# A change to a kernel

A Trainium2 kernel in raw Bass. Each change is traced through the code before it is run; then its result is given, and at the end why.

## The inputs

From the reference program:

~~~python
D_MODEL = 1024
BATCH = 1
SEQ = 512
DEPTH = 2
CHUNK = 64
N_MIXERS = 4
GROUP_WIDTH = D_MODEL // N_MIXERS
MIX_WIDTH = N_MIXERS * GROUP_WIDTH
GM_HEADS = 4
GM_HEAD_DIM = GROUP_WIDTH // GM_HEADS
GM_BLOCK = 128
MLA_HEADS = 4
MLA_NOPE_DIM = 64
MLA_ROPE_DIM = 32
MLA_QK_DIM = MLA_NOPE_DIM + MLA_ROPE_DIM
MLA_V_DIM = GROUP_WIDTH // MLA_HEADS
MLA_Q_RANK = 192
MLA_KV_RANK = 128
ROPE_THETA = 10000.0
ATTN_BLOCK = 128
S5_GROUP = 16
S5_GROUPS = GROUP_WIDTH // S5_GROUP
S5_STATE = 64
S5_DT_MIN = 1e-3
S5_DT_MAX = 1e-1
HG_HEADS = 4
HG_DK = GROUP_WIDTH // HG_HEADS
HG_DV = GROUP_WIDTH // HG_HEADS
D_FF = 2816
CONV_W = 3
DN_ALPHA = (2 * DEPTH) ** 0.25
DN_BETA = (8 * DEPTH) ** -0.25
ADA_SCALE = 0.25
IN_SIZES = (GROUP_WIDTH, GROUP_WIDTH, MLA_Q_RANK, MLA_KV_RANK, MLA_ROPE_DIM,
            GROUP_WIDTH, GROUP_WIDTH, GROUP_WIDTH, GROUP_WIDTH, GROUP_WIDTH)
IN_COLS = sum(IN_SIZES)
IN_SPLITS = tuple(sum(IN_SIZES[:i + 1]) for i in range(len(IN_SIZES) - 1))
~~~

The reference program's inputs, by name, type and shape:

~~~text
x: float32 [1, 512, 1024]
c: float32 [1, 1024]
ln_in_g: float32 [1024]
ln_in_b: float32 [1024]
hg_lb_logits: float32 [2, 256]
w_ada: float32 [2, 1024, 6144]
b_ada: float32 [2, 6144]
w_in: float32 [2, 1024, 2144]
gm_ln_g: float32 [2, 256]
gm_ln_b: float32 [2, 256]
gm_ws: float32 [2, 4, 128, 128]
gm_bs: float32 [2, 4, 128]
mla_q_norm: float32 [2, 192]
mla_kv_norm: float32 [2, 128]
mla_w_uq: float32 [2, 192, 384]
mla_w_ukv: float32 [2, 128, 512]
s5_a_re: float32 [2, 16, 64]
s5_a_im: float32 [2, 16, 64]
s5_b_re: float32 [2, 16, 64, 16]
s5_b_im: float32 [2, 16, 64, 16]
s5_c_re: float32 [2, 16, 16, 64]
s5_c_im: float32 [2, 16, 16, 64]
s5_d: float32 [2, 256]
s5_log_step: float32 [2, 16]
s5_w_glu: float32 [2, 256, 256]
s5_b_glu: float32 [2, 256]
hg_norm_g: float32 [2, 256]
merge_g: float32 [2, 1024]
w_out: float32 [2, 1024, 1024]
ln1_g: float32 [2, 1024]
ln1_b: float32 [2, 1024]
w_up: float32 [2, 1024, 5632]
conv_w: float32 [2, 3, 5632]
conv_b: float32 [2, 5632]
w_down: float32 [2, 2816, 1024]
ln2_g: float32 [2, 1024]
ln2_b: float32 [2, 1024]
~~~

## The kernel

This version passes the check below. Parts that the changes do not touch are left out, as marked.

~~~python
from contextlib import ExitStack
import concourse.bass as bass
from concourse import mybir
F32 = mybir.dt.float32
F32R = mybir.dt.float32r
I32 = mybir.dt.int32
ALU = mybir.AluOpType
ACT = mybir.ActivationFunctionType
AX_X = mybir.AxisListType.X
P = 128
D = 1024
T = 512
L = 2
KD = D // P
NB = T // P
CHUNK = 64
NCH = T // CHUNK
GW = 256
CT = GW // P
# ... lines 20 to 24 left out
HEADS = 4
HD = 64
ST = 8
SC = 8
# ... lines 29 to 39 left out
(U0, U1, F0, F1, Q0, Q1, I0, I1, G0, G1, CKV, CQ0, CQ1, AV0, AV1, AU0, AU1) = range(17)
NPROJ = 17
WIN = [CQ0, CQ1, CKV, F0, F1, U0, U1, Q0, Q1, I0, I1, G0, G1, AV0, AV1, AU0, AU1]
AT = {j: p for p, j in enumerate(WIN)}
# ... lines 44 to 46 left out
RING = 4
AHEAD = RING - 1
SLOT = KD * P
NCHUNK = len(ORDER)
def slot(l, n):
    return (l * NCHUNK + n) % RING
def landings(l, n):
    return 16 * ((l * NCHUNK + n) // RING + 1)
FIRST_OUT, FIRST_UP, FIRST_DOWN = POS[("out", 0)], POS[("up", 0)], POS[("down", 0)]
NSPLIT = NCHUNK - FIRST_OUT
SCRATCH = 24064
MOD_L = 48
# ... lines 59 to 64 left out
ARING = 2
assert MOD_BODY * (L + 1) == L * MOD_L and MOD_PRE + MOD_MIX == 5 * KD and MOD_FFN + MOD_LAG < 3 * KF
def mods_after(l, n):
    if l == 0 and n in MOD_AT:
        return range(*MOD_AT[n])
    i = n - (FIRST_UP + 4)
    if l == 0 and 0 <= i < MOD_FFN:
# ... lines 72 to 77 stand in the diff
      ("s5_are", CT * 64), ("s5_aim", CT * 64), ("s5_ls", CT * 64), ("s5_bre", CT * 64), ("s5_bim", CT * 64),
      ("s5_cre", ST * 16), ("s5_cim", ST * 16), ("s5_sre", ST), ("s5_sim", ST), ("s5_sls", ST),
      ("s5_d", CT), ("w_glu", CT * GW), ("b_glu", CT), ("hg_lb", CT * L), ("hg_sel", CT * L), ("hg_g", CT),
# ... lines 81 to 85 left out
def offsets(pack):
    at, o = {}, 0
    for name, n in pack:
        at[name] = (o, n)
# ... lines 90 to 95 left out
def trunk(nc, x, consts, c_row, par_a, par_b, w_ada, w_in, w_out, w_up, w_down, out):
    ctx = ExitStack()
    with ctx:
        def sb(name, shape, dt=F32):
            return ctx.enter_context(nc.sbuf_tensor(name, shape, dt))
        banks = [ctx.enter_context(nc.psum_tensor(f"bank{i}", [P, T], F32)) for i in range(8)]
# ... lines 102 to 106 left out
        hm, hm_r = twins("hm", [P, KD, T])
        ym, ym_r = twins("ym", [P, KD, T])
        ring, ring_r = twins("ring", [P, RING, SLOT])
# ... lines 110 to 116 left out
        g1p = sb("g1p", [P, KD])
        g2p = sb("g2p", [P, KD])
        ga = sb("ga", [P, 2, KD])
        gh = sb("gh", [P, 2, 2, KD])
        st = sb("st", [P, 64])
# ... lines 122 to 127 stand in the diff
            a = taken[0] if at is None else at
            if at is None:
                taken[0] += n
            assert a + n <= SCRATCH, a + n
            return scr[:, a:a + n]
        def tiles(ap, n, w=T):
            return ap.rearrange("p (n w) -> p n w", w=w)
# ... lines 135 to 140 left out
        kt0 = taken[0]
# ... lines 142 to 147 left out
        kc = tiles(carve(CT * T), CT)
# ... lines 149 to 152 left out
        ee = tiles(carve(CT * T), CT)
        sbd0 = taken[0]
        sbd = tiles(carve(CT * NCH * HD), CT * NCH, HD)
# ... lines 156 to 159 left out
        cs0 = taken[0]
        cos_t = carve(T)
        sin_t = carve(T)
        pin0 = taken[0]
# ... lines 164 to 169 stand in the diff
        pp = tiles(carve(2 * T, 0), 2)
        ptt = carve(T, 2 * T)
# ... lines 172 to 177 stand in the diff
        aps = carve(3 * 2 * P, bp0).rearrange("p (a r w) -> p a r w", a=3, r=2)
        pw = carve(SC * 2 * P, qh0).rearrange("p (e c r s) -> p e c r s", e=SC, c=CT, r=2)
# ... lines 180 to 188 left out
        ys, gate = pin, bp
# ... lines 190 to 192 left out
        yh = tiles(scr_r[:, 0:KD * T], KD)
        wh0 = KF * T
        wh = tiles(scr_r[:, wh0:wh0 + RING * SLOT], RING, SLOT)
# ... lines 196 to 205 left out
        def sems(*names):
            return {n: ctx.enter_context(nc.semaphore(n)) for n in names}
        ada_in = [ctx.enter_context(nc.semaphore(f"ada_in{i}")) for i in range(ARING)]
        landed = [ctx.enter_context(nc.semaphore(f"landed{i}")) for i in range(RING)]
        S = {
# ... lines 211 to 215 left out
            **sems("s5_dt", "s5_arg", "s5_trig", "s5_apow", "s5_pow", "s5_cap", "s5_mag", "s5_turn", "s5_tab", "s5_zero",
                   "s5_ud", "s5_us", "s5_wd", "s5_wv", "s5_wtmm", "s5_wt", "s5_kmm", "s5_k", "s5_kd", "s5_toe",
                   "s5_v", "s5_pin", "s5_bp", "s5_pout", "s5_h", "s5_ymm", "s5_yev", "s5_yt",
                   "s5_y", "s5_gelu", "s5_glu", "s5_gate", "s5_done"),
# ... lines 220 to 229 stand in the diff
        def inner(k):
# ... lines 231 to 234 left out
        def p_a(name, a=0, n=None):
            o, w = PA_AT[name]
            return pa[:, o + a:o + (w if n is None else a + n)]
# ... lines 238 to 240 left out
        def c_f(name, a=0, n=None):
            o, w = CF_AT[name]
            return cf[:, o + a:o + (w if n is None else a + n)]
        mag = p_a("s5_are", 0, T)
        ident = c_f("ident")
        ones = c_f("ones")
# ... lines 247 to 251 left out
            def post(self, ins):
                self.n += 1
                ins.then_inc(self.s, 1)
                return ins
            def settle(self):
                self.eng.wait_ge(self.s, self.n)
            def link(self, ins):
                self.post(ins)
                self.settle()
# ... lines 261 to 332 left out
        def _(pe):
            mm = nc.tensor.matmul
            def chunk(l, n):
# ... lines 336 to 351 stand in the diff
                return mm(dst, st[:, col:col + 1].to_broadcast([P, rows]), ident, start=True, stop=True)
            def norm_stats(n):
                for name, a, col in (("ln_sumx", 0, 64), ("ln_sumq", 1, 68)):
                    pe.wait_ge(S[name], n)
                    for b in range(NB):
                        last = mm(banks[7][:, col + b:col + b + 1], acc[:, a, b * P:(b + 1) * P], ones[:, 0:1],
                                  start=True, stop=True)
                last.then_inc(S["ln_stat"], 1)
                def keep_awake(count):
                    for _ in range(count):
                        mm(banks[6][:, :].rearrange("p (o t) -> p o t", t=P), ones, ident.rearrange("p (o t) -> p o t", o=1).to_broadcast([P, NB, P]), start=True, stop=True)
                keep_awake(1)
                for r in range(2):
                    pe.wait_ge(S["ln_rstd"], (n - 1) * 2 + (r + 1))
                    for b in range(NB):
                        last = spread(banks[r][:, b * P:(b + 1) * P], 12 + 4 * r + b, P)
                    last.then_inc(S["ln_bcast"], 1)
                keep_awake(2)
# ... lines 370 to 380 left out
            for l in range(L):
# ... lines 382 to 402 left out
                def level(step):
                    lv, c = step // 2, step % 2
                    if lv < len(LEVELS):
                        pe.wait_ge(S["hg_lqk"], l * (2 * len(LEVELS)) + step + 1)
                    if step == 0:
                        pe.wait_ge(S["hg_ktok"], l + 1)
                    elif step == 1:
                        pe.wait_ge(S["hg_s"], l * CT + CT)
                    else:
                        pe.wait_ge(S["hg_lcp"], l * 14 + step)
                    if step == 5:
                        pe.wait_ge(S["s5_y"], l * CT + CT)
                    for b in range(NB):
                        cols = slice(b * P, (b + 1) * P)
                        for hp in range(2):
                            rows = slice(64 * hp, 64 * hp + 64)
                            left = ee[rows, c, cols] if lv < len(LEVELS) else kc[rows, c, cols]
                            right = ee[rows, c, cols] if lv < len(LEVELS) else qt[rows, c, cols]
                            last = mm(banks[6 + hp][:, cols], left, right, start=True, stop=True)
                    last.then_inc(S["hg_lmm"], 1)
# ... lines 423 to 575 left out
                pe.wait_ge(S["r_sq"], l + 1)
                row_stats(ke, 2, QH, 72, ones[0:QH, 0:1])
                row_stats(qe[:, 0:1, :], 1, P, 76, ones[:, 0:1]).then_inc(S["r_stat"], 1)
# ... lines 579 to 585 stand in the diff
                last.then_inc(S["r_bcast"], 1)
# ... lines 587 to 658 left out
                project(AT[AU0], 1)
                level(9)
# ... lines 661 to 735 stand in the diff
                up = l * NSPLIT + (FIRST_UP - FIRST_OUT)
                pe.wait_ge(S["w_lo"], up + 2)
                pe.wait_ge(S["up_conv"], l * (2 * KF) + 2)
                pair = [parts(l, FIRST_UP + r) for r in range(2)]
                for k in range(KD):
                    pe.wait_ge(S["h_lo_odd" if k % 2 else "h_lo"], l * (KD // 2) + k // 2 + 1)
                    for r, (w_hi, w_lo) in enumerate(pair):
                        first, last = thrice(banks[2 + r][:, :], w_hi[:, k, :], w_lo[:, k, :], ym_r[:, k, :],
# ... lines 744 to 748 left out
                for m in range(2, 2 * KF):
                    w_hi, w_lo = parts(l, FIRST_UP + m)
# ... lines 751 to 785 left out
        def _(v):
# ... lines 787 to 827 left out
            def residual(done, n, m, bank, gain):
                v.wait_ge(S["resid_mm"], done * KD + n + 1)
                V.scalar_tensor_tensor(xa[:, m, :], bank, gain[:, m:m + 1], xa[:, m, :], ALU.mult, ALU.add)\
                    .then_inc(S["resid"], 1)
            def sum_x(done, n, order):
# ... lines 833 to 835 left out
                ins = V.tensor_tensor(acc[:, 0, :], xa[:, order[0], :] if n == 1 else acc[:, 0, :], xa[:, order[n], :],
# ... lines 837 to 841 left out
            def modulation(f, dst):
                w = early[f]
                v.wait_ge(early_in[f // 2], 32)
                V.scalar_tensor_tensor(w, w, 1.0, silu_c[:, :], ALU.mult, ALU.mult, accum_out=dst).then_inc(S["ada_used"], 1)
            def modulation_body(i):
                slot = i % ARING
# ... lines 848 to 859 stand in the diff
            V.memset(small[:, 90:91], 0.0).then_inc(S["mixers_done"], 1)
            V.memset(small[:, 91:92], 0.0).then_inc(S["layer_done"], 1)
# ... lines 862 to 873 left out
            for l in range(L):
# ... lines 875 to 882 left out
                for j in range(L):
                    ins = V.tensor_tensor(small[:, 46 + 2 * j:48 + 2 * j], lg[:, :, j], small[:, 44:46], ALU.subtract)
# ... lines 885 to 946 left out
                def chan_square(i):
                    a = aps[:, i, :, :]
                    ch.post(V.tensor_tensor(wsp[:, 0:2 * P].rearrange("p (r w) -> p r w", r=2), a, a, ALU.mult))
                    ch.post(V.scalar_tensor_tensor(aps[:, i + 1, 1, :], a[:, 0, :], 2.0, a[:, 1, :], ALU.mult, ALU.mult))
# ... lines 951 to 961 stand in the diff
# ... lines 962 to 967 left out
                    ins = V.tensor_tensor(pw[:, k:2 * k, :, 1, :], m[0][:, :, :, 1, :], m[1][:, :, :, 0, :], ALU.add)
                    if i < 2:
                        ch.link(ins)
                        chan_square(i)
                        if i == 0:
# ... lines 973 to 979 stand in the diff
                ch.settle()
                V.scalar_tensor_tensor(ckv[:, 0, :], ckv[:, 0, :], p_a("kv_norm"), banks[3][:, :], ALU.mult, ALU.mult)\
                    .then_inc(S["r_used"], 1)
# ... lines 983 to 1074 left out
                def level(s):
                    if s + 1 < 12:
                        operand(s + 1)
                    take(s)
                    if s + 2 < 12:
                        exponent(s + 2)
# ... lines 1081 to 1207 left out
                level(8)
# ... lines 1209 to 1215 stand in the diff
                for b in range(NB):
                    ch.post(V.bn_stats(bn[:, b, :], avt[:, b, :]))
                ch.settle()
                for b in range(NB):
# ... lines 1220 to 1241 stand in the diff
                                ALU.mult).then_inc(S["ln_par"], 1)
                ch.link(V.tensor_tensor(g1p[:, :], mods[:, l * MOD_L + 16:l * MOD_L + 24],
# ... lines 1244 to 1286 stand in the diff
                    v.wait_ge(S["h_hi"], l * KD + (k + 1))
# ... lines 1288 to 1295 left out
                for i in range(NP2):
                    o = PB_AT["conv_w"][0]
                    for r in range(4):
                        m = i * 4 + r
                        v.wait_ge(S["up_tap"], l * (2 * KF) + i * 4 + r + 1)
                        dst, bank = cv[:, r, :], banks[2 + r]
# ... lines 1302 to 1333 left out
        def _(a):
            A = nc.scalar.activation
            ch = Chain(a, S["act_chain"])
            def norm_square(before, n, k):
                if before is not None:
                    a.wait_ge(S["resid"], before + (n + 1))
                A(hm[:, k, :], xa[:, k, :], ACT.Square).then_inc(S["ln_sq"], 1)
# ... lines 1341 to 1359 left out
            A(acc[:, 0, :], banks[4][:, :], ACT.Identity).then_inc(S["ln_sumx"], 1)
            a.wait_ge(S["ln_accq"], 1)
            A(acc[:, 1, :], banks[5][:, :], ACT.Identity).then_inc(S["ln_sumq"], 1)
            norm(1)
# ... lines 1364 to 1371 stand in the diff
                a.wait_ge(S["ada_used"], MOD_PRE)
                if l == 0:
                    a.wait_ge(S["const_rest"], 16)
                    A(c_f("rope_s")[QK:P, :], c_f("rope_s")[NOPE:QK, :], ACT.Identity).then_inc(S["q_tab"], 1)
# ... lines 1376 to 1450 left out
                a.wait_ge(S["proj_out"], l * NPROJ + AT[CKV] + 1)
                A(qe[:, 0, :], ckv[:, 0, :], ACT.Square).then_inc(S["r_sq"], 1)
                a.wait_ge(S["s5_turn"], l + 1)
# ... lines 1454 to 1460 stand in the diff
                a.wait_ge(S["hg_f"], l * CT + CT)
# ... lines 1462 to 1532 left out
                a.wait_ge(S["proj_out"], l * NPROJ + AT[AV1] + 1)
                A(avt[:, :, :], avt[:, :, :], ACT.Gelu_apprx_tanh).then_inc(S["gm_act"], 1)
                evict(AT[AU0])
# ... lines 1536 to 1575 stand in the diff
                for k in range(KD):
# ... lines 1577 to 1581 left out
                for i in range(NP2):
                    for r in range(4):
# ... lines 1584 to 1586 left out
                        A(cv[:, r, :], banks[2 + r][:, :], ACT.Identity, scale=pb[:, bass.ds(m * 3 + (o + 2), 1)],
                          bias=pb[:, bass.ds(m + ob, 1)]).then_inc(S["up_tap"], 1)
# ... lines 1589 to 1609 left out
        @block.gpsimd
# ... lines 1611 to 1616 stand in the diff
                    g.wait_ge(S["ln_sq"], norms * KD + n + 1)
                    ins = G.tensor_tensor(acc[:, 1, :], hm[:, order[0], :] if n == 1 else acc[:, 1, :], hm[:, order[n], :],
# ... lines 1619 to 1633 left out
            for l in range(L):
# ... lines 1635 to 1695 left out
                for r in range(2):
                    g.wait_ge(S["s5_pout"], 2 * l + r + 1)
                    G.memset(grid(hh[:, r, :])[:, :, 0:1], 0.0)
                    G.tensor_tensor(grid(hh[:, r, :])[:, :, 1:NSC], grid(pout[:, 0, :])[:, :, 0:NSC - 1],
# ... lines 1700 to 1712 stand in the diff
                        if m == KD - 1:
# ... lines 1714 to 1732 left out
    def chunks(w, nk=KD):
# ... lines 1734 to 1737 left out
    at = np.cumsum((0,) + sizes)
# ... lines 1739 to 1747 left out
    wide = lambda v: np.broadcast_to(v.reshape(L, 1, -1), (L, P, v.reshape(L, -1).shape[1]))
# ... lines 1749 to 1788 left out
    head = np.stack([p // 64 == g for g in range(2)], 1).astype(float)
# ... lines 1790 to 1799 left out
    const.update(b_ada=cols(a["b_ada"].reshape(-1)), lng=cols(a["ln_in_g"]), lnb=cols(a["ln_in_b"]))
# ... lines 1801 to 1820 left out
~~~

## The check

Each version is built for the chip and then run in the instruction-level simulator with its race detector on. The run must end, and the outputs must be finite and agree with the reference within bounds. A version can fail by a data race, a semaphore race, a deadlock, NaN or inf, wrong values, a read of memory that it has not written, or a refusal by the build. The simulator fills memory that was never written with NaN and refuses most reads of bytes that still belong to an earlier tile. The race detector takes semaphore waits and drains, with what follows from them, as order. Queue order serves between TensorE's matmuls and transposes, except in the row-tile case below; on another engine it does not order a compute instruction's write after an earlier compute instruction's read, whatever the distance. It also counts as data races, when nothing orders them, two engines on one PSUM bank and 32-partition quadrant, reads included; two matmuls from different row tiles of one tiling mode into one bank and quadrant; and two Pool instructions in which different Q7 cores both read or both write the same 16 partitions, the cores being counted from each operand's start partition. A wait on an engine's compute instruction covers its earlier compute instructions. Most reads of SBUF or PSUM bytes last written under another tensor's name are refused, padding included.

## Change 1, to the kernel above

~~~diff
--- before.py
+++ after.py
@@ -72,6 +72,13 @@
         return range(MOD_MIX + i, MOD_MIX + i + 1)
     return range(0)
 DOWN_DONE = [KD - 1] + list(range(KD - 1))
+TAIL_NORMS = ["g1", "g2", "hg", "g0", "g3"]
+NTAIL = len(TAIL_NORMS)
+TAIL_AT = {name: i + 1 for i, name in enumerate(TAIL_NORMS)}
+RSTD_AT = {1: 48, 2: 52, 0: 60, 3: 40}
+OUT_K = [2, 3, 4, 5, 0, 1, 6, 7]
+OUT_BANK = [2, 5, 4, 0]
+OUT_WIDE = 3
 TAIL = 4
 PA = [("gm_g", GW), ("gm_b", GW), ("gm_ws", HEADS * P), ("gm_bs", CT * P),
       ("q_norm", 2), ("kv_norm", 1), ("w_uq", 2 * HEADS * QK), ("w_uqs", 2 * HEADS * ROPE), ("w_ukv", 2 * GW),
@@ -122,6 +129,7 @@
         sa = sb("sa", [P, 160])
         sx = sb("sx", [P, 88])
         small = sb("small", [P, 96])
+        neg_half = sb("neg_half", [P, 16])
         scr, scr_r = twins("scr", [P, SCRATCH])
         taken = [0]
         def carve(n, at=None):
@@ -164,6 +172,7 @@
         pin = tiles(carve(2 * T), 2)
         bp0 = taken[0]
         bp = tiles(carve(2 * T), 2)
+        wm = tiles(scr_r[:, kt0:kt0 + RING * SLOT], RING, SLOT)
         bc = ym[:, 0:2, :]
         ke = ym[:, 6:8, :]
         wuc = ym[:, 2:4, :].rearrange("p k (h m) -> p k h m", m=P)
@@ -172,6 +181,7 @@
         us = carve(NG * NSC, kro0).rearrange("p (g c) -> p g c", c=NSC)
         ketok = tiles(carve(CT * T, sg0), CT)
         avt = tiles(carve(NB * GW, cs0), NB, GW)
+        gmo = tiles(carve(CT * T, cs0), CT)
         acc = bp
         wsp = carve(12 * P, att0)
         qtmp = att
@@ -220,10 +230,11 @@
             **sems("hg_lb", "hg_lbe", "hg_sig"),
             **sems("hg_f", "hg_lnf", "hg_arg", "hg_exp", "hg_ke", "hg_ktr", "hg_ktok", "hg_u", "hg_s", "hg_zero",
                    "hg_larg", "hg_lexp", "hg_lqk", "hg_lmm", "hg_lcp", "hg_omm", "hg_osq", "hg_done"),
-            **sems("r_sq", "m_sq", "r_stat", "r_var", "r_sd", "r_rstd", "r_bcast", "r_used"),
+            **sems("r_sq", "m_sq", "m_add", "r_stat", "r_var", "r_sd", "r_rstd", "r_bcast", "r_used",
+                   "t_stat", "t_var", "t_rstd", "t_bcast"),
             **sems("q_mm", "q_out", "k_mm", "k_out", "v_mm", "v_out", "sc_mm", "sc_max", "sc_exp", "sc_norm", "pt_mm", "pt_out",
                    "pv_mm", "pv_out", "q_par", "q_tab", "sc_rows"),
-            **sems("gm_act", "gm_var", "gm_sd", "gm_vn", "gm_mm", "gm_done"),
+            **sems("gm_act", "gm_var", "gm_sd", "gm_vn", "gm_mm", "gm_out", "gm_done"),
             **sems("up_mm", "up_tap", "up_mid", "up_conv", "up_silu", "up_h"),
             **sems("w_hi", "w_lo", "y_out", "y_hi", "y_lo", "h_hi", "h_lo", "h_lo_odd", "f_hi", "f_lo", "down_mm"),
         }
@@ -336,16 +347,17 @@
                 pe.wait_ge(landed[slot(l, n)], landings(l, n))
                 return ring[:, slot(l, n), :].rearrange("p (k m) -> p k m", m=P)
             def parts(l, n):
-                return [a[:, slot(l, n), :].rearrange("p (k m) -> p k m", m=P) for a in (wh, ring_r)]
+                high = wm if n < FIRST_UP else wh
+                return [a[:, slot(l, n), :].rearrange("p (k m) -> p k m", m=P) for a in (high, ring_r)]
             def thrice(dst, w_hi, w_lo, x_hi, x_lo, start, stop):
                 first = mm(dst, w_hi, x_hi, start=start, stop=False)
                 mm(dst, w_lo, x_hi, start=False, stop=False)
                 return first, mm(dst, w_hi, x_lo, start=False, stop=stop)
-            def row_stats(src, nk, rows, col, rhs):
+            def row_stats(src, nk, rows, col, rhs, bank=7):
                 w = rhs.shape[-1]
                 for b in range(NB):
                     for k in range(nk):
-                        last = mm(banks[7][:, col + w * b:col + w * (b + 1)], src[0:rows, k, b * P:(b + 1) * P],
+                        last = mm(banks[bank][:, col + w * b:col + w * (b + 1)], src[0:rows, k, b * P:(b + 1) * P],
                                   rhs, start=(k == 0), stop=(k == nk - 1))
                 return last
             def spread(dst, col, rows):
@@ -579,7 +591,7 @@
                 project(AT[F0], 2)
                 project(AT[F1], 0)
                 project(AT[F1], 1)
-                pe.wait_ge(S["r_rstd"], l * 3 + 1)
+                pe.wait_ge(S["r_rstd"], l + 1)
                 for r in range(2):
                     for b in range(NB):
                         last = spread(banks[2 + r][:, b * P:(b + 1) * P], 40 + 4 * r + b, P)
@@ -661,75 +673,133 @@
                 project(AT[AU0], 2)
                 level(10)
                 attend(18)
-                project(AT[AU1], 0)
-                level(11)
-                project(AT[AU1], 1)
-                level(12)
-                project(AT[AU1], 2)
-                level(13)
-                pe.wait_ge(S["pv_out"], l * 16 + 16)
-                pe.wait_ge(S["hg_lcp"], l * 14 + 14)
-                for c in range(CT):
+                def glu():
+                    pe.wait_ge(S["s5_gelu"], l * CT + CT)
+                    pe.wait_ge(S["pv_out"], l * 16 + 16)
+                    wg = p_a("w_glu").rearrange("p (k n) -> p k n", n=GW)
+                    for m in range(CT):
+                        for k in range(CT):
+                            last = mm(banks[4 + m][:, :], wg[:, k, m * P:(m + 1) * P], ys[:, k, :], start=(k == 0),
+                                      stop=(k == CT - 1))
+                    last.then_inc(S["s5_glu"], 1)
+                def gate_tokens():
+                    pe.wait_ge(S["gm_vn"], l + 1)
+                    pe.wait_ge(S["pv_out"], l * 16 + 16)
+                    wsT = p_a("gm_ws").rearrange("p (h i) -> p h i", i=P)
+                    for c in range(CT):
+                        for b in range(NB):
+                            for hp in range(2):
+                                h = 2 * c + hp
+                                last = mm(banks[2 + c][64 * hp:64 * hp + 64, b * P:(b + 1) * P],
+                                          avt[:, b, h * HD:(h + 1) * HD], wsT[:, h, :], start=True, stop=True)
+                    last.then_inc(S["gm_mm"], 1)
+                def join(c):
+                    if c == 0:
+                        pe.wait_ge(S["hg_lcp"], l * 14 + 13)
+                        pe.wait_ge(S["proj_out"], l * NPROJ + AT[AU0] + 1)
+                    else:
+                        pe.wait_ge(S["hg_lcp"], l * 14 + 14)
+                        pe.wait_ge(S["proj_out"], l * NPROJ + NPROJ)
                     halves = [slice(64 * hp, 64 * hp + 64) for hp in range(2)]
                     for n in range(1, NCH):
                         for rows in halves:
-                            mm(banks[4 + c][rows, n * 64:(n + 1) * 64], sbd[rows, c * NCH + n, :],
+                            mm(banks[1 - c][rows, n * 64:(n + 1) * 64], sbd[rows, c * NCH + n, :],
                                qe[rows, c, n * 64:(n + 1) * 64], start=(n == 1), stop=False, skip_group_check=True)
                     for b in range(NB):
                         for hp, rows in enumerate(halves):
                             h = 2 * c + hp
-                            last = mm(banks[4 + c][rows, b * P:(b + 1) * P],
+                            last = mm(banks[1 - c][rows, b * P:(b + 1) * P],
                                       vtok[:, b, h * HD:(h + 1) * HD], att[:, h, b * P:(b + 1) * P],
                                       start=False, stop=True, skip_group_check=True)
-                last.then_inc(S["hg_omm"], 1)
-                pe.wait_ge(S["gm_vn"], l + 1)
-                wsT = p_a("gm_ws").rearrange("p (h i) -> p h i", i=P)
-                for c in range(CT):
-                    for hp in range(2):
+                    last.then_inc(S["hg_omm"], 1)
+                def heads_stats(c):
+                    pe.wait_ge(S["hg_osq"], l * CT + c + 1)
+                    pe.wait_ge(S["s5_gate"], l + 1)
+                    last = row_stats(ee[:, c:c + 1, :], 1, P, 80 + 2 * NB * c, c_f("head"), 5)
+                    if c == CT - 1:
+                        last.then_inc(S["t_stat"], 1)
+                def heads_spread():
+                    pe.wait_ge(S["t_rstd"], l * NTAIL + TAIL_AT["hg"])
+                    pe.wait_ge(S["gm_out"], l + 1)
+                    for c in range(CT):
                         for b in range(NB):
-                            h = 2 * c + hp
-                            last = mm(banks[2 + c][64 * hp:64 * hp + 64, b * P:(b + 1) * P],
-                                      avt[:, b, h * HD:(h + 1) * HD], wsT[:, h, :], start=True, stop=True)
-                last.then_inc(S["gm_mm"], 1)
-                pe.wait_ge(S["s5_gelu"], l * CT + CT)
-                pe.wait_ge(S["proj_out"], l * NPROJ + NPROJ)
-                wg = p_a("w_glu").rearrange("p (k n) -> p k n", n=GW)
-                for m in range(CT):
-                    for k in range(CT):
-                        last = mm(banks[m][:, :], wg[:, k, m * P:(m + 1) * P], ys[:, k, :], start=(k == 0),
-                                  stop=(k == CT - 1))
-                last.then_inc(S["s5_glu"], 1)
-                pe.wait_ge(S["hg_osq"], l + 1)
-                for c in range(CT):
-                    last = row_stats(ee[:, c:c + 1, :], 1, P, 80 + 2 * NB * c, c_f("head"))
-                last.then_inc(S["r_stat"], 1)
-                pe.wait_ge(S["r_rstd"], l * 3 + 2)
-                pe.wait_ge(S["s5_gate"], l + 1)
-                for h in range(HEADS):
+                            for hp in range(2):
+                                last = spread(banks[(6, 3)[c]][64 * hp:64 * hp + 64, b * P:(b + 1) * P],
+                                              24 + 8 * c + 2 * b + hp, 64)
+                    last.then_inc(S["t_bcast"], 1)
+                def group_stats(g, n):
+                    if g == 3:
+                        pe.wait_ge(S["m_sq"], l * KD + KD)
+                    else:
+                        pe.wait_ge(S["m_add"], l * 3 + n)
+                    row_stats(hm[:, 2 * g:2 * g + (2 if g == 3 else 1), :], 2 if g == 3 else 1, P, 96 + NB * g, ones[:, 0:1],
+                              6 if g == 2 else 7).then_inc(S["t_stat"], 1)
+                def group_spread(g, bank):
+                    pe.wait_ge(S["t_rstd"], l * NTAIL + TAIL_AT[f"g{g}"])
+                    if g == 1:
+                        pe.wait_ge(S["gm_out"], l + 1)
+                    elif g == 2:
+                        pe.wait_ge(S["s5_gate"], l + 1)
+                    else:
+                        pe.wait_ge(S["hg_done"], l * CT + CT)
                     for b in range(NB):
-                        last = spread(banks[h // 2][64 * (h % 2):64 * (h % 2) + 64, b * P:(b + 1) * P],
-                                      24 + 8 * (h // 2) + 2 * b + h % 2, 64)
-                    last.then_inc(S["r_bcast"], 1)
-                for n, g in enumerate((1, 0, 2, 3)):
-                    pe.wait_ge(S["m_sq"], l * 8 + (2 * n + 2))
-                    last = row_stats(hm[:, 2 * g:2 * g + 2, :], 2, P, 96 + NB * g, ones[:, 0:1])
-                last.then_inc(S["r_stat"], 1)
-                pe.wait_ge(S["r_rstd"], l * 3 + 3)
-                for g in range(4):
-                    for b in range(NB):
-                        last = spread(banks[g][:, b * P:(b + 1) * P], 24 + 4 * g + b, P)
-                    last.then_inc(S["r_bcast"], 1)
+                        last = spread(banks[bank][:, b * P:(b + 1) * P], RSTD_AT[g] + b, P)
+                    last.then_inc(S["t_bcast"], 1)
+                project(AT[AU1], 0)
+                level(11)
+                glu()
+                project(AT[AU1], 1)
+                level(12)
+                project(AT[AU1], 2)
+                gate_tokens()
+                level(13)
+                join(0)
+                join(1)
+                group_stats(1, 1)
+                group_stats(2, 2)
+                heads_stats(0)
+                heads_stats(1)
+                group_spread(1, 2)
+                group_spread(2, 4)
+                heads_spread()
+                group_stats(0, 3)
+                wide = [parts(l, FIRST_OUT + m) for m in range(OUT_WIDE)]
+                def out_slice(n):
+                    k = OUT_K[n]
+                    pe.wait_ge(S["y_lo"], l * KD + n + 1)
+                    for m, (w_hi, w_lo) in enumerate(wide):
+                        if n == 0:
+                            pe.wait_ge(S["w_lo"], l * NSPLIT + (m + 1))
+                            if m == 2:
+                                pe.wait_ge(S["y_out"], l * KD + 4)
+                        first, last = thrice(banks[OUT_BANK[m]][:, :], w_hi[:, k, :], w_lo[:, k, :], yh[:, k, :],
+                                             ym_r[:, k, :], n == 0, False)
+                        if n == 0 and m == 0:
+                            first.then_inc(S["chunk_used"], 1)
+                out_slice(0)
+                out_slice(1)
+                group_spread(0, 6)
+                out_slice(2)
+                out_slice(3)
+                group_stats(3, 0)
+                out_slice(4)
+                group_spread(3, 3)
+                out_slice(5)
                 for m in range(KD):
                     w_hi, w_lo = parts(l, FIRST_OUT + m)
                     pe.wait_ge(S["w_lo"], l * NSPLIT + (m + 1))
+                    if m == 3:
+                        pe.wait_ge(S["hg_done"], l * CT + CT)
                     if m >= 4:
                         pe.wait_ge(S["resid"], (2 * l) * KD + m - 3)
-                    for k in range(KD):
+                    start = KD - 2 if m < OUT_WIDE else 0
+                    for n in range(start, KD):
+                        k = OUT_K[n]
                         if m == 0:
-                            pe.wait_ge(S["y_lo"], l * KD + (k + 1))
-                        first, last = thrice(banks[m % 4][:, :], w_hi[:, k, :], w_lo[:, k, :], yh[:, k, :],
-                                             ym_r[:, k, :], k == 0, k == KD - 1)
-                        if k == 0:
+                            pe.wait_ge(S["y_lo"], l * KD + n + 1)
+                        first, last = thrice(banks[OUT_BANK[m % 4]][:, :], w_hi[:, k, :], w_lo[:, k, :], yh[:, k, :],
+                                             ym_r[:, k, :], n == 0, n == KD - 1)
+                        if n == start and m:
                             first.then_inc(S["chunk_used"], 1)
                     last.then_inc(S["resid_mm"], 1)
                 norm_stats(2 * l + 2)
@@ -848,12 +918,10 @@
                 v.wait_ge(ada_in[slot], 16 * (i // ARING + 1))
                 V.scalar_tensor_tensor(ada[:, slot, :], ada[:, slot, :], 1.0, silu_c[:, :], ALU.mult, ALU.mult,
                                        accum_out=mods[:, MOD_PRE + i:MOD_PRE + i + 1]).then_inc(S["ada_used"], 1)
-            def rows_rstd(n_stat, n_sd, cols, width, inv_n, eps, dst):
-                v.wait_ge(S["r_stat"], n_stat)
-                V.tensor_scalar(st[:, dst:dst + width], banks[7][:, cols:cols + width], inv_n, eps, ALU.mult, ALU.add)\
-                    .then_inc(S["r_var"], 1)
-                v.wait_ge(S["r_sd"], n_sd)
-                V.reciprocal(st[:, dst:dst + width], st[:, dst:dst + width]).then_inc(S["r_rstd"], 1)
+            def tail_var(l, name, bank, cols, width, inv_n, dst):
+                v.wait_ge(S["t_stat"], l * NTAIL + TAIL_AT[name])
+                V.tensor_scalar(st[:, dst:dst + width], banks[bank][:, cols:cols + width], inv_n, 1e-6, ALU.mult, ALU.add)\
+                    .then_inc(S["t_var"], 1)
             v.wait_ge(S["const_in"], 16)
             V.tensor_scalar(ga[:, :, :], c_f("lng", 0, 2 * KD).rearrange("p (a b) -> p a b", a=2), ALPHA, None, ALU.mult)\
                 .then_inc(S["ln_par"], 1)
@@ -951,11 +1019,11 @@
                     ch.settle()
                     ch.link(V.tensor_tensor(aps[:, i + 1, 0, :], W(0), W(1), ALU.subtract))
                 def latent_rstd():
-                    v.wait_ge(S["r_stat"], l * 3 + 1)
+                    v.wait_ge(S["r_stat"], l + 1)
                     ch.post(V.tensor_scalar(st[:, 40:44], banks[7][:, 72:76], 1.0 / QR, 1e-6, ALU.mult, ALU.add))
                     ch.settle()
                     V.tensor_scalar(st[:, 44:48], banks[7][:, 76:80], 1.0 / P, 1e-6, ALU.mult, ALU.add).then_inc(S["r_var"], 1)
-                    v.wait_ge(S["r_sd"], l * 3 + 1)
+                    v.wait_ge(S["r_sd"], l + 1)
                     V.reciprocal(st[:, 40:48], st[:, 40:48]).then_inc(S["r_rstd"], 1)
                 for i, k in enumerate((1, 2, 4)):
                     m = [d[:, 0:k * 2 * P].rearrange("p (e c r s) -> p e c r s", e=k, c=CT, r=2) for d in dm]
@@ -973,7 +1041,7 @@
                             latent_rstd()
                     else:
                         ins.then_inc(S["s5_pow"], 1)
-                v.wait_ge(S["r_bcast"], l * 9 + 1)
+                v.wait_ge(S["r_bcast"], l + 1)
                 for k in range(2):
                     ch.post(V.scalar_tensor_tensor(cq[0:QH, k, :], cq[0:QH, k, :], p_a("q_norm", k, 1)[0:QH, :],
                                                    banks[2][0:QH, :], ALU.mult, ALU.mult))
@@ -1209,7 +1277,6 @@
                 level(9)
                 mods_mix(21)
                 level(10)
-                level(11)
                 v.wait_ge(S["gm_act"], l + 1)
                 bn = small[:, 0:24].rearrange("p (b s) -> p b s", b=NB)
                 ag = small[:, 24:32].rearrange("p (b s) -> p b s", b=NB)
@@ -1220,22 +1287,72 @@
                     ch.post(V.bn_aggr(ag[:, b, :], bn[:, b, :]))
                 ch.settle()
                 V.tensor_scalar(st[:, 56:60], ag[:, :, 1], 1e-5, None, ALU.add).then_inc(S["gm_var"], 1)
+                level(11)
                 mods_mix(22)
+                for b in range(NB):
+                    ch.post(V.scalar_tensor_tensor(avt[:, b, :], avt[:, b, :], ag[:, b, 0:1], p_a("gm_g"), ALU.subtract,
+                                                   ALU.mult))
+                ch.settle()
+                v.wait_ge(S["gm_sd"], l + 1)
+                for b in range(NB):
+                    ins = V.scalar_tensor_tensor(avt[:, b, :], avt[:, b, :], st[:, 56 + b:57 + b], p_a("gm_b"), ALU.mult,
+                                                 ALU.add)
+                ins.then_inc(S["gm_vn"], 1)
                 take(12)
                 mods_mix(23)
-                v.wait_ge(S["gm_sd"], l + 1)
-                ch.link(V.reciprocal(st[:, 56:60], st[:, 56:60]))
-                for b in range(NB):
-                    ch.post(V.tensor_scalar(avt[:, b, :], avt[:, b, :], ag[:, b, 0:1], st[:, 56 + b:57 + b], ALU.subtract,
-                                            ALU.mult))
-                ch.settle()
-                for b in range(NB):
-                    ch.post(V.tensor_tensor(avt[:, b, :], avt[:, b, :], p_a("gm_g"), ALU.mult))
-                ch.settle()
-                for b in range(NB):
-                    ins = V.tensor_tensor(avt[:, b, :], avt[:, b, :], p_a("gm_b"), ALU.add)
-                ins.then_inc(S["gm_vn"], 1)
+                v.wait_ge(S["s5_gate"], l + 1)
+                for c in range(CT):
+                    ins = V.tensor_tensor(ym[:, 4 + c, :].rearrange("p (x s) -> p s x", s=SC),
+                                          ys[:, c, :].rearrange("p (s x) -> p s x", s=SC),
+                                          gate[:, c, :].rearrange("p (s x) -> p s x", s=SC), ALU.mult)
+                    ins.then_inc(S["s5_done"], 1)
                 take(13)
+                v.wait_ge(S["gm_mm"], l + 1)
+                tokens = lambda a: a.rearrange("p (b t) -> p b t", t=P)
+                for c in range(CT):
+                    ins = V.tensor_tensor(tokens(gmo[:, c, :]), tokens(banks[2 + c][:, :]),
+                                          p_a("gm_bs", c * P, P).rearrange("p (o t) -> p o t", o=1).to_broadcast([P, NB, P]),
+                                          ALU.add)
+                ins.then_inc(S["gm_out"], 1)
+                v.wait_ge(S["gm_out"], l + 1)
+                v.wait_ge(S["proj_out"], l * NPROJ + NPROJ)
+                for c in range(CT):
+                    V.tensor_tensor(ym[:, c, :], ym[:, c, :], gmo[:, c, :], ALU.mult).then_inc(S["gm_done"], 1)
+                def group_scale(g, bank, n):
+                    v.wait_ge(S["t_bcast"], l * NTAIL + TAIL_AT[f"g{g}"])
+                    for c in range(2):
+                        V.scalar_tensor_tensor(ym[:, 2 * g + c, :], ym[:, 2 * g + c, :], p_a("merge", 2 * g + c, 1),
+                                               banks[bank][:, :], ALU.mult, ALU.mult).then_inc(S["y_out"], 1)
+                def low_part(n):
+                    k = OUT_K[n]
+                    v.wait_ge(S["y_hi"], l * KD + (n + 1))
+                    V.tensor_tensor(ym_r[:, k, :], ym[:, k, :], yh[:, k, :].bitcast(F32), ALU.subtract)\
+                        .then_inc(S["y_lo"], 1)
+                tail_var(l, "g1", 7, 100, NB, 1.0 / GW, RSTD_AT[1])
+                tail_var(l, "g2", 6, 104, NB, 1.0 / GW, RSTD_AT[2])
+                tail_var(l, "hg", 5, 80, 16, 1.0 / HD, 24)
+                group_scale(1, 2, 0)
+                group_scale(2, 4, 2)
+                low_part(0)
+                low_part(1)
+                v.wait_ge(S["hg_sig"], l + 1)
+                v.wait_ge(S["t_bcast"], l * NTAIL + TAIL_AT["hg"])
+                for c in range(CT):
+                    ch.post(V.scalar_tensor_tensor(ym[:, 6 + c, :], ym[:, 6 + c, :], p_a("hg_g", c, 1), banks[(6, 3)[c]][:, :],
+                                                   ALU.mult, ALU.mult))
+                ch.settle()
+                for c in range(CT):
+                    V.tensor_tensor(ym[:, 6 + c, :], ym[:, 6 + c, :], banks[1 - c][:, :], ALU.mult).then_inc(S["hg_done"], 1)
+                tail_var(l, "g0", 7, 96, NB, 1.0 / GW, RSTD_AT[0])
+                low_part(2)
+                low_part(3)
+                group_scale(0, 6, 4)
+                tail_var(l, "g3", 7, 108, NB, 1.0 / GW, RSTD_AT[3])
+                low_part(4)
+                low_part(5)
+                group_scale(3, 3, 6)
+                low_part(6)
+                low_part(7)
                 v.wait_ge(S["ada_used"], MOD_PRE + MOD_MIX if l == 0 else L * MOD_L)
                 v.wait_ge(S["ln_x"], (2 * l + 1) * KD)
                 V.tensor_scalar(ga[:, :, :], p_a("ln1_g", 0, 2 * KD).rearrange("p (a b) -> p a b", a=2), ALPHA, None,
@@ -1244,43 +1361,8 @@
                                         c_f("b_ada")[:, l * MOD_L + 16:l * MOD_L + 24], ALU.add))
                 ch.post(V.tensor_scalar(g1p[:, :], g1p[:, :], 1.0, None, ALU.add))
                 modulated(l, 1)
-                v.wait_ge(S["gm_mm"], l + 1)
-                for c in range(CT):
-                    for b in range(NB):
-                        cols = slice(b * P, (b + 1) * P)
-                        ch.post(V.tensor_tensor(kc[:, c, cols], banks[2 + c][:, cols], p_a("gm_bs", c * P, P), ALU.add))
-                ch.settle()
-                v.wait_ge(S["proj_out"], l * NPROJ + NPROJ)
-                for c in range(CT):
-                    ins = V.tensor_tensor(ym[:, c, :], ym[:, c, :], kc[:, c, :], ALU.mult)
-                    ins.then_inc(S["gm_done"], 1)
-                v.wait_ge(S["s5_gate"], l + 1)
-                for c in range(CT):
-                    ins = V.tensor_tensor(ym[:, 4 + c, :].rearrange("p (x s) -> p s x", s=SC),
-                                          ys[:, c, :].rearrange("p (s x) -> p s x", s=SC),
-                                          gate[:, c, :].rearrange("p (s x) -> p s x", s=SC), ALU.mult)
-                    ins.then_inc(S["s5_done"], 1)
-                rows_rstd(l * 3 + 2, l * 3 + 2, 80, 16, 1.0 / HD, 1e-6, 24)
-                v.wait_ge(S["hg_sig"], l + 1)
-                v.wait_ge(S["r_bcast"], l * 9 + 5)
-                for c in range(CT):
-                    ch.post(V.scalar_tensor_tensor(ym[:, 6 + c, :], ym[:, 6 + c, :], p_a("hg_g", c, 1), banks[c][:, :],
-                                                   ALU.mult, ALU.mult))
-                ch.settle()
-                for c in range(CT):
-                    V.tensor_tensor(ym[:, 6 + c, :], ym[:, 6 + c, :], banks[4 + c][:, :], ALU.mult).then_inc(S["hg_done"], 1)
-                rows_rstd(l * 3 + 3, l * 3 + 3, 96, 16, 1.0 / GW, 1e-6, 24)
-                for g in range(4):
-                    v.wait_ge(S["r_bcast"], l * 9 + 5 + g + 1)
-                    for c in range(2):
-                        V.scalar_tensor_tensor(ym[:, 2 * g + c, :], ym[:, 2 * g + c, :], p_a("merge", 2 * g + c, 1),
-                                               banks[g][:, :], ALU.mult, ALU.mult).then_inc(S["y_out"], 1)
-                for k in range(KD):
-                    v.wait_ge(S["y_hi"], l * KD + (k + 1))
-                    V.tensor_tensor(ym_r[:, k, :], ym[:, k, :], yh[:, k, :].bitcast(F32), ALU.subtract)\
-                        .then_inc(S["y_lo"], 1)
                 for m in range(KD):
-                    residual(2 * l, m, m, banks[m % 4][:, :], g1p)
+                    residual(2 * l, m, m, banks[OUT_BANK[m % 4]][:, :], g1p)
                     sum_x(2 * l, m, range(KD))
                 V.memset(small[:, 90:91], 0.0).then_inc(S["mixers_done"], 1)
                 def h_low(k):
@@ -1364,8 +1446,9 @@
             affine(1, True)
             def weights_high(l, q):
                 n = FIRST_OUT + q
+                high = wm if n < FIRST_UP else wh
                 a.wait_ge(landed[slot(l, n)], landings(l, n))
-                A(wh[:, slot(l, n), :], ring[:, slot(l, n), :], ACT.Identity).then_inc(S["w_hi"], 1)
+                A(high[:, slot(l, n), :], ring[:, slot(l, n), :], ACT.Identity).then_inc(S["w_hi"], 1)
             for l in range(L):
                 W = lambda i: wsp[:, i * P:(i + 1) * P]
                 a.wait_ge(S["para_in"], 16 * l + 16)
@@ -1454,7 +1537,7 @@
                 ch.link(A(cos_t, sin_t, ACT.Abs))
                 A(sin_t, sin_t, ACT.Sin, scale=-TWO_PI)
                 A(cos_t, cos_t, ACT.Sin, scale=-TWO_PI, bias=c_f("half_pi")).then_inc(S["s5_tab"], 1)
-                a.wait_ge(S["r_var"], l * 3 + 1)
+                a.wait_ge(S["r_var"], l + 1)
                 A(st[:, 40:48], st[:, 40:48], ACT.Sqrt).then_inc(S["r_sd"], 1)
                 evict(AT[F0])
                 evict(AT[F1])
@@ -1536,40 +1619,48 @@
                 for c in range(CT):
                     a.wait_ge(S["s5_y"], l * CT + c + 1)
                     A(ys[:, c, :], ys[:, c, :], ACT.Gelu_apprx_tanh).then_inc(S["s5_gelu"], 1)
-                a.wait_ge(S["gm_var"], l + 1)
-                A(st[:, 56:60], st[:, 56:60], ACT.Sqrt).then_inc(S["gm_sd"], 1)
                 attend(18)
-                evict(AT[AU1])
-                a.wait_ge(S["hg_omm"], l + 1)
-                A(ee[:, 0, :], banks[4][:, :], ACT.Square)
-                A(ee[:, 1, :], banks[5][:, :], ACT.Square).then_inc(S["hg_osq"], 1)
+                a.wait_ge(S["proj_out"], l * NPROJ + AT[G1] + 1)
                 A(ym[:, 6, :], ym[:, 6, :], ACT.Sigmoid)
                 A(ym[:, 7, :], ym[:, 7, :], ACT.Sigmoid).then_inc(S["hg_sig"], 1)
                 a.wait_ge(S["s5_glu"], l + 1)
-                A(gate[:, 0, :], banks[0][:, :], ACT.Sigmoid, bias=p_a("b_glu", 0, 1))
-                A(gate[:, 1, :], banks[1][:, :], ACT.Sigmoid, bias=p_a("b_glu", 1, 1)).then_inc(S["s5_gate"], 1)
-                a.wait_ge(S["r_var"], l * 3 + 2)
-                A(st[:, 24:40], st[:, 24:40], ACT.Sqrt).then_inc(S["r_sd"], 1)
+                A(gate[:, 0, :], banks[4][:, :], ACT.Sigmoid, bias=p_a("b_glu", 0, 1))
+                A(gate[:, 1, :], banks[5][:, :], ACT.Sigmoid, bias=p_a("b_glu", 1, 1)).then_inc(S["s5_gate"], 1)
+                A(small[:, 93:94], c_f("half_pi"), ACT.Gelu_apprx_tanh)
+                a.wait_ge(S["hg_u"], l * CT + CT)
+                weights_high(l, 0)
+                weights_high(l, 1)
+                evict(AT[AU1])
+                a.wait_ge(S["pv_out"], l * 16 + 16)
                 for k in (2, 3):
-                    A(hm[:, k, :], ym[:, k, :], ACT.Square).then_inc(S["m_sq"], 1)
-                a.wait_ge(S["gm_done"], l * CT + CT)
-                for k in (0, 1):
                     A(hm[:, k, :], ym[:, k, :], ACT.Square).then_inc(S["m_sq"], 1)
                 a.wait_ge(S["s5_done"], l * CT + CT)
                 for k in (4, 5):
                     A(hm[:, k, :], ym[:, k, :], ACT.Square).then_inc(S["m_sq"], 1)
                 for c in range(CT):
+                    a.wait_ge(S["hg_omm"], l * CT + c + 1)
+                    A(ee[:, c, :], banks[1 - c][:, :], ACT.Square).then_inc(S["hg_osq"], 1)
+                a.wait_ge(S["gm_done"], l * CT + CT)
+                for k in (0, 1):
+                    A(hm[:, k, :], ym[:, k, :], ACT.Square).then_inc(S["m_sq"], 1)
+                weights_high(l, 2)
+                def high_part(n):
+                    k = OUT_K[n]
+                    a.wait_ge(S["y_out"], l * KD + (n + 1))
+                    A(yh[:, k, :], ym[:, k, :], ACT.Identity).then_inc(S["y_hi"], 1)
+                for n in range(4):
+                    high_part(n)
+                for c in range(CT):
                     a.wait_ge(S["hg_done"], l * CT + c + 1)
                     A(hm[:, 6 + c, :], ym[:, 6 + c, :], ACT.Square).then_inc(S["m_sq"], 1)
-                a.wait_ge(S["r_var"], l * 3 + 3)
-                A(st[:, 24:40], st[:, 24:40], ACT.Sqrt).then_inc(S["r_sd"], 1)
-                for q in range(AHEAD):
-                    weights_high(l, q)
-                for k in range(KD):
-                    a.wait_ge(S["y_out"], l * KD + (k + 1))
-                    A(yh[:, k, :], ym[:, k, :], ACT.Identity).then_inc(S["y_hi"], 1)
+                high_part(4)
+                high_part(5)
+                weights_high(l, 3)
+                high_part(6)
+                high_part(7)
                 for m in range(KD):
-                    weights_high(l, AHEAD + m)
+                    if m:
+                        weights_high(l, AHEAD + m)
                     norm_square((2 * l) * KD, m, m)
                 norm(2 * l + 2)
                 a.wait_ge(S["h_par"], 2 * l + 2)
@@ -1611,6 +1702,7 @@
         def _(g):
             G = nc.gpsimd
             ch = Chain(g, S["pool_chain"])
+            ch.link(G.memset(neg_half[:, :], -0.5))
             G.memset(zero, 0.0).then_inc(S["s5_mag"], 1)
             def sum_q(norms, order):
                 for n in range(1, KD):
@@ -1700,13 +1792,34 @@
                                     grid(pout[:, 1, :])[:, :, 0:NSC - 1], ALU.subtract).then_inc(S["s5_h"], 1)
                 def weights_low(q):
                     at = slot(l, FIRST_OUT + q)
+                    high = wm if FIRST_OUT + q < FIRST_UP else wh
                     g.wait_ge(S["w_hi"], l * NSPLIT + (q + 1))
-                    G.tensor_tensor(ring_r[:, at, :], ring[:, at, :], wh[:, at, :].bitcast(F32), ALU.subtract)\
+                    G.tensor_tensor(ring_r[:, at, :], ring[:, at, :], high[:, at, :].bitcast(F32), ALU.subtract)\
                         .then_inc(S["w_lo"], 1)
-                for q in range(AHEAD):
-                    weights_low(q)
+                def tail_rstd(name, a, b):
+                    g.wait_ge(S["t_var"], l * NTAIL + TAIL_AT[name])
+                    G.tensor_tensor(st[:, a:b], st[:, a:b], neg_half[:, 0:b - a], ALU.pow).then_inc(S["t_rstd"], 1)
+                def pair_sum(g0, n):
+                    g.wait_ge(S["m_sq"], l * KD + 2 * n)
+                    G.tensor_tensor(hm[:, 2 * g0, :], hm[:, 2 * g0, :], hm[:, 2 * g0 + 1, :], ALU.add)\
+                        .then_inc(S["m_add"], 1)
+                g.wait_ge(S["gm_var"], l + 1)
+                G.tensor_tensor(st[:, 56:60], st[:, 56:60], neg_half[:, 0:4], ALU.pow).then_inc(S["gm_sd"], 1)
+                weights_low(0)
+                weights_low(1)
+                pair_sum(1, 1)
+                pair_sum(2, 2)
+                tail_rstd("g1", RSTD_AT[1], RSTD_AT[1] + NB)
+                tail_rstd("g2", RSTD_AT[2], RSTD_AT[2] + NB)
+                tail_rstd("hg", 24, 40)
+                pair_sum(0, 3)
+                weights_low(2)
+                tail_rstd("g0", RSTD_AT[0], RSTD_AT[0] + NB)
+                tail_rstd("g3", RSTD_AT[3], RSTD_AT[3] + NB)
+                weights_low(3)
                 for m in range(KD):
-                    weights_low(AHEAD + m)
+                    if m:
+                        weights_low(AHEAD + m)
                     if m:
                         g.wait_ge(S["ln_sq"], (2 * l + 1) * KD + m + 1)
                         ins = G.tensor_tensor(acc[:, 1, :], hm[:, 0, :] if m == 1 else acc[:, 1, :], hm[:, m, :], ALU.add)
~~~

### Trace

1. Hunks in diff order.
 - Constants: TAIL_NORMS (t_* order g1, g2, hg, g0, g3), RSTD_AT, OUT_K, OUT_BANK.
 - Buffers: `neg_half` [P,16]; `wm`, 4096 floats at kt0; `gmo`, 1024 floats at cs0.
 - Semaphores: m_add, t_stat, t_var, t_rstd, t_bcast, gm_out. r_* drop to one per layer; hg_omm and hg_osq rise to CT per layer.
 - PE: `parts` picks wm below FIRST_UP. The tail is split into glu (banks 4, 5), gate_tokens (2, 3), join (1, 0), stats (7, 6, 5), spreads (2, 4, 6/3, 6, 3), and out slices in banks 2, 5, 4, 0.
 - Vector: gated normalisation earlier, tail reordered, modulation after it.
 - Scalar: earlier sigmoids, squares and weight splits, no tail Sqrt.
 - Pool: pow, pair sums, four early weight splits.

2. Does each t_* wait meet its own increment? PE increments t_stat in group_stats(1), group_stats(2), heads_stats(1), group_stats(0), group_stats(3): 5l+1 to 5l+5. Vector calls tail_var for g1, g2, hg, g0, g3; Pool calls tail_rstd in the same order; PE's spreads are g1, g2, hg, g0, g3. All four match TAIL_AT. One engine increments each semaphore.

3. m_sq: Scalar squares k=2,3 (8l+2), 4,5 (+4), 0,1 (+6), 6,7 (+8). `pair_sum(1,1)`, `(2,2)`, `(0,3)` wait for +2, +4, +6, and `group_stats(3,0)` for +8. m_add is waited at 3l+1, 3l+2, 3l+3 in Pool's order. Does a square overwrite hm while a projection reads it? Every tail square follows `evict(AT[AU1])`, the last projection.

4. y_out: group_scale runs on groups 1, 2, 0, 3, so increments 1 to 8 finish k=2,3,4,5,0,1,6,7, which is OUT_K. high_part, low_part and out_slice all index OUT_K. In-place writes of ym by group_scale come after the squares that read them, through m_sq, the pair sum or stats, t_stat and t_bcast.

5. Banks 6 and 7 against the level copies: could group_stats(1) write bank 7 while Vector does take(13)? join(1) waits hg_lcp 14l+14 and precedes it in PE program order, so no. Level 13's bank 6 and 7 outputs are therefore taken. group_stats(0) in bank 7 follows the g1 spread, whose t_rstd rests on Vector's read for g1. heads_spread in bank 6 waits for the hg t_rstd, after Vector's g2 read of bank 6. group_spread(0,6) waits hg_done 2l+2, after both heads factors are read, and group_spread(3,3) waits the same.

6. Banks 4 and 5: glu waits pv_out 16l+16 and Scalar reads after s5_glu. heads_stats (5) and group_spread(2,4) wait s5_gate. Banks 2 and 3: gate_tokens waits pv_out, the spread into 2 waits gm_out, and heads_spread also waits gm_out. Banks 1 and 0: join(0) waits for AU0's eviction, join(1) for NPROJ. Which bank `project` uses is in omitted lines. The old glu wrote banks 0 and 1 behind the NPROJ wait, consistent with alternation.

7. Out banks: slice 0 waits y_lo 8l+1, incremented by Vector after group_scale(1) and (2) and after tail_var hg, so banks 2, 5 and 4 have been read. Bank 0 for m=3 waits hg_done. For m=4, resid 16l+1 covers bank 2. For m=7, `m - 3`=4 covers bank 0. Accumulation: n=0 starts and n=7 stops. Slices 0 to 5 plus n=6,7 give eight terms for m=0..2. Spreads between slices use banks 6 and 3 and group_stats(3) uses bank 7, so none clears the bits of banks 2, 5 or 4.

8. join(0) before the last level's copy: it needs att for heads 0 and 1. Steps alternate c, and the 13th copy is step 12, c=0. `hg_lcp >= 14l+13` is exact.

9. Ring use: chunk_used for m=0 comes in out_slice(0), then once for each m=1..7 (`n == start and m`): eight. Chunk FIRST_OUT+3 replaces FIRST_OUT-1 once m=0 has begun. FIRST_OUT+4 takes m=0's slot; its release is m=1's matmul at n=6 in the final loop, after m=0's last matmul. Scalar splits q=0,1,2,3 and then 4..10 for m=1..7; Pool does the same. No count is lost.

10. Deadlock walk. PE glu needs s5_gelu and pv_out; Scalar gives s5_gelu before attend(18), already issued on PE. PE gate_tokens needs gm_vn; Vector reaches it after level(11), which PE issued before glu, and gm_sd comes from Pool after gm_var. PE level(13) needs take(12), which Vector does after gm_vn. Vector waits s5_gate before take(13); Scalar needs only glu, the G1 projection and earlier work. Scalar's first split chunks need chunk_used of earlier projections.
 Later: out_slice(0) needs w_lo for q=2. Pool gets there after tail_rstd hg and m_sq 8l+6, both produced before any out slice. high_part(0) follows weights_high(l,2), released by AU1's first matmul. Vector's low_part(4) needs high_part(4), which needs group_scale(0), whose spread follows out_slice(1). low_part(6) follows group_scale(3), whose spread follows out_slice(4). weights_high(l,3) needs only out_slice(0). No cycle.

11. wm at kt0 for 4096 floats: is anything alive there? Scalar writes it after attend(18) and `hg_u`. Score reads of keys precede Scalar's exponentials; hg_u covers ketok at sg0. Danger would be kc, still read by levels 12 and 13. Its start depends on the omitted carves between kt0 and kc. Heads of keys at 4·512 = 2048, `vb` of 4·256 = 1024, and ketok's 1024 would end exactly at 4096, but this is an estimate. The printed lines show no overlap.

12. gmo shares avt's bytes; Vector writes it after gm_mm, when PE has finished reading avt. The product waits gm_out first. The new normalisation, (x-mean)·g, settle, ·rstd + b, is algebraically the old one, and pow with -0.5 replaces sqrt and reciprocal. neg_half is written and settled on Pool before use. Its 64 bytes are small. Pool touches only SBUF (st, hm, ring), as the Trainium skill's PSUM page requires.

13. st columns: hg 24:40, g3 40:44, g1 48:52, g2 52:56, gm 56:60, g0 60:64: disjoint, inside 64. The latent use of 40:48 is long finished. Per-partition scalars with settled writers: st[:,56+b] waits gm_sd; ag was settled before gm_var.

14. Removed settles: `ch.post(V.tensor_scalar(g1p...1.0...))` was once followed by the ch.settle of the kc block. Now `modulated(l, 1)` and then `residual`, which reads `gain[:, m:m+1]` and waits only resid_mm. The Trainium skill's Vector page says the pipeline drain does not make such a read safe. The body of modulated is left out. Any settle inside it waits for the chain count that includes this post, and a helper building gh from several dependent steps would have one. This remains the open point, not a shown fault.

15. Later users: norm_stats in bank 7 and keep_awake in bank 6 follow out slices whose y_lo waits cover Vector's tail reads. acc aliases gate, whose last read is s5_done, well before sum_x. wh now starts at q=8, later than before.

16. Weighing: counts, bank order, ring and waits all close. The riskiest new access is wm's early write over scratch, guarded by `a.wait_ge(S["hg_u"], l * CT + CT)` and attend(18). Next is g1p's read behind an unseen helper. Neither is shown to fail, so the forecast is a pass, with some room for a race.

Verdict before the run: it passes the check (chance of passing: 73 in 100).

### Result

The version passed the check. It also gave the right result on a Trainium2 chip.

## Why change 1 passed

A near version failed with a data race:

~~~text
PsumBankConflict: PSUM bank conflict (core 0): DVE READ(bank7) and the earlier PE WRITE(bank7) both use PSUM bank 7, partitions 0-31, and nothing orders them: the earlier instruction is PE instruction #772 and engine DVE is only synchronized with PE instructions through #762.
Prior Instruction I-1678 :  PE Matmult out=[dt.float32@bank7_set+90:[[512, 128], [1, 2]]] in=[dt.float32@cf_set+352:[[3575, 128], [1, 2]], dt.float32@scr_set+15488:[[24064, 128], [1, 128]]] start_tensor_calc=True stop_tensor_calc=True tile_size=(128, 128) tile_position=(0, 0) 
[cut]
~~~

From that version to this one (the hunks that bear on the fault; 2 others are left out):

~~~diff
--- before.py
+++ after.py
@@ -354,9 +354,9 @@
                 mm(dst, w_lo, x_hi, start=False, stop=False)
                 return first, mm(dst, w_hi, x_lo, start=False, stop=stop)
-            def row_stats(src, nk, rows, col, rhs):
+            def row_stats(src, nk, rows, col, rhs, bank=7):
                 w = rhs.shape[-1]
                 for b in range(NB):
                     for k in range(nk):
-                        last = mm(banks[7][:, col + w * b:col + w * (b + 1)], src[0:rows, k, b * P:(b + 1) * P],
+                        last = mm(banks[bank][:, col + w * b:col + w * (b + 1)], src[0:rows, k, b * P:(b + 1) * P],
                                   rhs, start=(k == 0), stop=(k == nk - 1))
                 return last
@@ -715,5 +715,6 @@
                 def heads_stats(c):
                     pe.wait_ge(S["hg_osq"], l * CT + c + 1)
-                    last = row_stats(ee[:, c:c + 1, :], 1, P, 80 + 2 * NB * c, c_f("head"))
+                    pe.wait_ge(S["s5_gate"], l + 1)
+                    last = row_stats(ee[:, c:c + 1, :], 1, P, 80 + 2 * NB * c, c_f("head"), 5)
                     if c == CT - 1:
                         last.then_inc(S["t_stat"], 1)
@@ -732,6 +733,6 @@
                     else:
                         pe.wait_ge(S["m_add"], l * 3 + n)
-                    row_stats(hm[:, 2 * g:2 * g + (2 if g == 3 else 1), :], 2 if g == 3 else 1, P, 96 + NB * g, ones[:, 0:1])\
-                        .then_inc(S["t_stat"], 1)
+                    row_stats(hm[:, 2 * g:2 * g + (2 if g == 3 else 1), :], 2 if g == 3 else 1, P, 96 + NB * g, ones[:, 0:1],
+                              6 if g == 2 else 7).then_inc(S["t_stat"], 1)
                 def group_spread(g, bank):
                     pe.wait_ge(S["t_rstd"], l * NTAIL + TAIL_AT[f"g{g}"])
@@ -919,7 +919,7 @@
                 V.scalar_tensor_tensor(ada[:, slot, :], ada[:, slot, :], 1.0, silu_c[:, :], ALU.mult, ALU.mult,
                                        accum_out=mods[:, MOD_PRE + i:MOD_PRE + i + 1]).then_inc(S["ada_used"], 1)
-            def tail_var(l, name, cols, width, inv_n, dst):
+            def tail_var(l, name, bank, cols, width, inv_n, dst):
                 v.wait_ge(S["t_stat"], l * NTAIL + TAIL_AT[name])
-                V.tensor_scalar(st[:, dst:dst + width], banks[7][:, cols:cols + width], inv_n, 1e-6, ALU.mult, ALU.add)\
+                V.tensor_scalar(st[:, dst:dst + width], banks[bank][:, cols:cols + width], inv_n, 1e-6, ALU.mult, ALU.add)\
                     .then_inc(S["t_var"], 1)
             v.wait_ge(S["const_in"], 16)
@@ -1329,7 +1329,7 @@
                     V.tensor_tensor(ym_r[:, k, :], ym[:, k, :], yh[:, k, :].bitcast(F32), ALU.subtract)\
                         .then_inc(S["y_lo"], 1)
-                tail_var(l, "g1", 100, NB, 1.0 / GW, RSTD_AT[1])
-                tail_var(l, "g2", 104, NB, 1.0 / GW, RSTD_AT[2])
-                tail_var(l, "hg", 80, 16, 1.0 / HD, 24)
+                tail_var(l, "g1", 7, 100, NB, 1.0 / GW, RSTD_AT[1])
+                tail_var(l, "g2", 6, 104, NB, 1.0 / GW, RSTD_AT[2])
+                tail_var(l, "hg", 5, 80, 16, 1.0 / HD, 24)
                 group_scale(1, 2, 0)
                 group_scale(2, 4, 2)
@@ -1344,9 +1344,9 @@
                 for c in range(CT):
                     V.tensor_tensor(ym[:, 6 + c, :], ym[:, 6 + c, :], banks[1 - c][:, :], ALU.mult).then_inc(S["hg_done"], 1)
-                tail_var(l, "g0", 96, NB, 1.0 / GW, RSTD_AT[0])
+                tail_var(l, "g0", 7, 96, NB, 1.0 / GW, RSTD_AT[0])
                 low_part(2)
                 low_part(3)
                 group_scale(0, 6, 4)
-                tail_var(l, "g3", 108, NB, 1.0 / GW, RSTD_AT[3])
+                tail_var(l, "g3", 7, 108, NB, 1.0 / GW, RSTD_AT[3])
                 low_part(4)
                 low_part(5)
~~~

Bank 7 could most easily have broken. PE issues `group_stats(1, 1)`, `group_stats(2, 2)`, `heads_stats(0)` and `heads_stats(1)` with no wait for Vector's reads between them.

The near version put all of these sums in bank 7. The blamed write at column 90 is 80 + 8·1 + 2·1, so it is `heads_stats(1)` with b=1. From #762 to #772 there are ten matmuls: four of group 2, four of `heads_stats(0)` and two of `heads_stats(1)`. PE #762 is then the end of group 1's statistics, so the Vector read is likely `tail_var` for g1, whose t_stat wait covers nothing later.

Distinct columns do not help. The PSUM page and the message both key the conflict on bank and quadrant.

The passing version uses `6 if g == 2 else 7` and `c_f("head"), 5`, and Vector reads banks 7, 6 and 5. The next bank 7 write, `group_stats(0, 3)`, follows `group_spread(1, 2)`. That spread waits for t_rstd, which Pool raises after Vector's t_var. `group_stats(3, 0)` likewise follows g0's t_rstd. Bank 5's earlier Scalar read is closed by `pe.wait_ge(S["s5_gate"], l + 1)`.

The trace in hindsight. The forecast was right. Step 5 decided it: it makes `group_stats(0)` the next bank 7 writer after g1's read. Steps 6 and 7 close bank 5 before and after the head statistics. Step 5 did not spell out group 3's reuse of bank 7, which g0's t_rstd closes. Step 11 rested on guessed sizes for omitted carves, step 14 on the unseen body of `modulated`, and step 6 on unseen bank choices in `project`. The simulator pass settles that the checker found no race in these places; the correct chip result shows no harm there, but not which line orders them. Step 16 ranked the wm write above the bank 7 sharing that broke the near version.

To carry over. When a change splits PSUM statistics so that Vector reads one group while TensorE computes the next, check that the groups still in flight use different banks, or that each write waits for the previous read. Distinct columns of one bank are not enough.
